# A change to a kernel

A Trainium2 kernel in Tile. Each change is traced through the code before it is run; then its result is given, and at the end why.

## The inputs

From the reference program:

~~~python
D_MODEL = 1024
BATCH = 1
SEQ = 256
DEPTH = 2
GRID_W = 64
Q_BLOCK = 128
HEAD_DIM = 64
ROPE_THETA = 10000.0
RMS_EPS = 1e-6
LN_EPS = 1e-5
A_HEADS = 4
A_KV_HEADS = 2
B_HEADS = 4
NA_WIN_H = 8
NA_WIN_W = 16
C_HEADS = 4
C_NOPE = 64
C_ROPE = 32
C_V = 64
C_Q_RANK = 192
C_KV_RANK = 128
D_CH = 256
CONV_W = 31
N_BRANCH = 4
MIX_W = 256
D_FF = 2816
N_EXPERTS = 8
TOP_K = 2
D_FF_EXPERT = 3584
ALPHA = (2 * DEPTH) ** 0.25
BETA = (8 * DEPTH) ** -0.25
D_IN = ((A_HEADS + 2 * A_KV_HEADS) * HEAD_DIM + 3 * B_HEADS * HEAD_DIM
        + C_Q_RANK + C_KV_RANK + C_ROPE + 2 * D_CH + N_BRANCH * D_MODEL)
kernel_name = 'hybrid_gated_encoder_block'
~~~

The reference program's inputs, by name, type and shape:

~~~text
x: float32 [1, 256, 1024]
ln_in_g: float32 [1024]
ln_in_b: float32 [1024]
w_in: float32 [2, 1024, 6240]
a_q_norm: float32 [2, 64]
a_k_norm: float32 [2, 64]
b_rpb: float32 [2, 4, 15, 31]
c_q_norm: float32 [2, 192]
c_kv_norm: float32 [2, 128]
c_w_uq: float32 [2, 192, 384]
c_w_ukv: float32 [2, 128, 512]
d_conv_w: float32 [2, 31, 1, 256]
d_conv_b: float32 [2, 256]
d_ln_g: float32 [2, 256]
d_ln_b: float32 [2, 256]
w_branch: float32 [2, 4, 256, 1024]
w_out: float32 [2, 1024, 1024]
ln_mix_g: float32 [2, 1024]
ln_mix_b: float32 [2, 1024]
ffn_w1: float32 [1, 1024, 2816]
ffn_w3: float32 [1, 1024, 2816]
ffn_w2: float32 [1, 2816, 1024]
moe_router: float32 [1, 1024, 8]
moe_w1: float32 [1, 8, 1024, 3584]
moe_w3: float32 [1, 8, 1024, 3584]
moe_w2: float32 [1, 8, 3584, 1024]
ln_ffn_g: float32 [2, 1024]
ln_ffn_b: float32 [2, 1024]
~~~

## The kernel

This version passes the check below. Parts that the changes do not touch are left out, as marked.

~~~python
import math
from contextlib import ExitStack, nullcontext
import numpy as np
import concourse.bass as bass
import concourse.tile as tile
from concourse import mybir
from concourse.bass import ds
from concourse.masks import make_identity
F32 = mybir.dt.float32
F32R = mybir.dt.float32r
BF16 = mybir.dt.bfloat16
I32 = mybir.dt.int32
# ... lines 13 to 15 left out
AX = mybir.AxisListType
PSUM = bass.MemoryType.PSUM
D = 1024
S = 256
DEPTH = 2
GRID_W = 64
FF = 2816
NE = 8
FFE = 3584
NU = 42
ALPHA = (2 * DEPTH) ** 0.25
LN_EPS = 1e-5
RMS_EPS = 1e-6
CONV = 31
# ... lines 30 to 38 stand in the diff
    seq = []
    for l in range(DEPTH):
        for c, n in (("A", 2048), ("Bqk", 2048)):
            seq += [((c, l, u), n) for u in range(2)]
        seq.append((("Bv", l, 0), 2048))
        seq += [(("C", l, u), 1408) for u in range(2)]
        seq += [(("glu", l, u), 2048) for u in range(2)]
        for n in range(4):
            seq += [(("gate", l, n, h, u), 2048) for h in range(2) for u in range(2)]
            seq.append((("branch", l, n), 2048))
        seq += [(("out", l, h, u), 2048) for h in range(2) for u in range(2)]
        if l == 0:
            seq += [(("f1", j, u), 2048) for j in range(FF // 256) for u in range(2)]
            seq += [(("f2", j), 2048) for j in range(FF // 256)]
    place, off = {}, 0
    for k, n in seq:
        place[k] = (off, n)
        off += 128 * n
    return place, off
PLACE, PRE = _units()
def trunk(tc, A, out):
    nc = tc.nc
    ctx = ExitStack()
    pool = lambda name, **kw: ctx.enter_context(tc.tile_pool(name=name, **kw))
    cst = pool("cst", bufs=1)
    rawp = pool("raw", bufs=4)
# ... lines 65 to 70 stand in the diff
    sps = pool("sps", bufs=2, space=PSUM)
    trp = pool("trp", bufs=2, space=PSUM)
    def f(ap):
        return ap.bitcast(F32)
    def load_gb(i):
        g = lnp.tile([128, 2 * D], F32, name="gb")
        src = A["lnp"]
        nc.sync.dma_start(g, bass.AP(tensor=src.tensor, offset=src.offset + i * 2 * D, ap=[[0, 128], [1, 2 * D]]))
        return g.rearrange("p (a d) -> p a d", a=2)
    x_in = xp.tile([128, 2, D], F32, name="x")
    for t in range(2):
        nc.sync.dma_start(x_in[:, t], A["x"][t * 128:(t + 1) * 128, :])
    gb0 = load_gb(0)
# ... lines 84 to 91 stand in the diff
        raw = (pool or rawp).tile([128, 2048], F32, name="raw", tag=tag, **({"bufs": bufs} if bufs else {}))
        for i in range(parts):
            c = slice(i * n // parts, (i + 1) * n // parts)
            nc.sync.dma_start(raw[:, c], src[:, c])
        return raw
    def split(raw, n=2048):
        w = Split(n)
        for h in range(2):
            w.half(raw, h)
        return w
    class Split:
# ... lines 103 to 109 stand in the diff
            (eng or nc.vector).tensor_tensor(wl, raw[:, h * self.n:(h + 1) * self.n], f(wh), op=ALU.subtract)
        def half(self, raw, h, eng=None):
            self.high(raw, h)
            self.low(raw, h, eng)
        def at(self, a, n):
            h, a = divmod(a, self.n)
            return [w[:, a:a + n] for w in self.w[h]]
    later, ahead = [], []
    def unit(*key):
        for _ in range(5):
            if later:
                later.pop(0)()
        if ahead:
            ahead.pop(0)()
        off, n = PLACE[key]
        src = A["wpre"]
        return split(fetch(bass.AP(tensor=src.tensor, offset=src.offset + off, ap=[[n, 128], [1, n]]), n=n), n)
    def hilo(hi, lo, src, eng=None):
        nc.scalar.activation(hi, src, AF.Copy)
        (eng or nc.vector).tensor_tensor(lo, src, f(hi), op=ALU.subtract)
    def mm3(ps, ops, start, stop):
        n = len(ops)
        for q, (i, j) in enumerate(((0, 2), (0, 3), (1, 2))):
            for k, o in enumerate(ops):
                nc.tensor.matmul(ps, o[i], o[j], start=start and q == 0 and k == 0, stop=stop and q == 2 and k == n - 1)
    def rsqrt(out, var, scale, eps):
        n = out.shape[-1]
        if scale is None:
            nc.vector.tensor_scalar(out, var, eps, None, op0=ALU.add)
        else:
            nc.vector.tensor_scalar(out, var, scale, eps, op0=ALU.mult, op1=ALU.add)
# ... lines 141 to 152 left out
    def scaled(xn, gb, mean, rs):
        for h in range(2):
            c = slice(h * 512, (h + 1) * 512)
            nc.vector.scalar_tensor_tensor(xn[:, c], xn[:, c], mean, gb[:, 0, c],
                                           op0=ALU.subtract, op1=ALU.mult)
            nc.vector.scalar_tensor_tensor(xn[:, c], xn[:, c], rs, gb[:, 1, c],
                                           op0=ALU.mult, op1=ALU.add)
    class NormOfSums:
        def __init__(self, xn, gb):
            self.xn, self.gb = xn, gb
            self.half = [slice(h * 512, (h + 1) * 512) for h in range(2)]
# ... lines 164 to 185 left out
    class Residual:
        def __init__(self, x, ps, gb):
            self.x, self.ps, self.gb, self.xn, self.st = x, ps, gb, None, {}
        def half(self, t, h):
            c = slice(h * 512, (h + 1) * 512)
            xn = self.xn[:, t, c]
            nc.vector.scalar_tensor_tensor(xn, self.x[t][:, c], ALPHA, self.ps[t][h], op0=ALU.mult, op1=ALU.add)
            nc.vector.bn_stats(self.st[t][:, h], xn)
# ... lines 194 to 204 left out
    def spin(ps, n):
        for _ in range(n):
            nc.tensor.matmul(ps, ident, ident, start=True, stop=True)
    def transposed(t, src, idle=0):
        for j in range(2):
            ps = trp.tile([128, 4, 128], F32, name="tr")
# ... lines 211 to 216 left out
    def gemm_tok(keys, n, by_tile=False):
        ps = [mm.tile([128, 512], F32, name="mm") for _ in range(2)]
        per = 8 // len(keys)
        todo = []
        for u, key in enumerate(keys):
            w = unit(*key)
            todo += [(t, u, w) for t in range(2)]
            if not by_tile:
                part(todo, ps, per, n, False)
                todo = []
        part(sorted(todo, key=lambda a: a[0]), ps, per, n)
        return ps
    def part(todo, ps, per, n, by_tile=True):
        for h in (None,) if by_tile else (0, 1):
            for t, u, w in todo:
                for g in (h,) if h is not None else (0, 1):
                    ops = []
# ... lines 234 to 237 left out
    def gemm_feat(keys):
        ps = [mm.tile([128, 2, 128], F32, name="mm") for _ in range(4)]
        for u, key in enumerate(keys):
            w = unit(*key)
            for h in range(2):
                for b in range(4):
                    ops = []
# ... lines 245 to 258 left out
    def blocks(i, *shapes):
        z, off, out = zp.tile([128, 2048], F32, name="z", tag=f"z{i}"), 0, []
        for p, a, n in shapes:
            out.append(z[:p, off:off + a * n].rearrange("p (a n) -> p a n", a=a))
            off += a * n
        return out
# ... lines 265 to 289 left out
                ptp = trp.tile([128, 2, S], F32, name="tr")
# ... lines 291 to 294 left out
            yp = trp.tile([128, S], F32, name="tr")
# ... lines 296 to 299 left out
    def mixer(l, xs, gb):
        x = []
        with tc.tile_pool(name=f"mix{l}", bufs=1, reuse_waits="tile") as mp:
            with tc.manual_schedule() if l == 0 else nullcontext():
                pa = [mm.tile([128, 512], F32, name="mm") for _ in range(2)]
# ... lines 305 to 344 left out
                ps = trp.tile([128, 3, 128], F32, name="tr")
# ... lines 346 to 359 left out
            pc = gemm_tok([("C", l, 0), ("C", l, 1)], 352)
# ... lines 361 to 371 left out
                ps = trp.tile([128, 3, 128], F32, name="tr")
# ... lines 373 to 383 left out
                pq = mm.tile([128, 512], F32, name="mm")
                pk = mm.tile([128, 512], F32, name="mm")
# ... lines 386 to 409 left out
                    ps = trp.tile([128, 4, 128], F32, name="tr")
# ... lines 411 to 437 left out
            for n in range(4):
# ... lines 439 to 444 left out
                        ps = trp.tile([128, S], F32, name="tr")
# ... lines 446 to 455 left out
                        ps = trp.tile([128, S], F32, name="tr")
# ... lines 457 to 462 left out
                gate = []
                for h in range(2):
                    pg = gemm_tok([("gate", l, n, h, 0), ("gate", l, n, h, 1)], 512)
                    g = mp.tile([128, 2, 512], F32, name="gate", bufs=3)
# ... lines 467 to 478 left out
                for t in range(2):
                    for h in range(2):
                        ps = mm.tile([128, 512], F32, name="mm")
                        ops = []
# ... lines 483 to 485 left out
                        mm3(ps, ops, True, True)
                        c = slice(h * 512, (h + 1) * 512)
                        if n == 0:
                            nc.vector.tensor_tensor(merged[:, t, c], ps, gate[h][:, t], op=ALU.mult)
                        else:
                            nc.vector.tensor_tensor(gate[h][:, t], ps, gate[h][:, t], op=ALU.mult)
                            nc.vector.tensor_tensor(merged[:, t, c], merged[:, t, c], gate[h][:, t], op=ALU.add)
# ... lines 493 to 496 left out
    def swiglu(fp, ps):
        s = fp.tile([128, 256], F32, name="fs", bufs=2)
        nc.scalar.activation(s, ps[:, 0:256], AF.Silu)
        nc.vector.tensor_tensor(s, ps[:, 256:512], s, op=ALU.mult)
        return s
    def ffn(xs, gb):
        with tc.tile_pool(name="ffn", bufs=1, reuse_waits="tile") as fp:
            x = []
            for t in range(2):
                x.append(xs(t))
                transposed(t, x[t], 2)
            gt = gb()
            nj = FF // 256
            hh, hl = [], []
            z, = blocks(0, (128, 4, 512))
            for j in range(nj):
                ps = gemm_tok([("f1", j, 0), ("f1", j, 1)], 512)
                tr = trp.tile([128, 2, S], F32, name="tr")
                for t in range(2):
                    s = swiglu(fp, ps[t])
                    for i in range(2):
                        nc.tensor.transpose(tr[:, i, t * 128:(t + 1) * 128], s[:, i * 128:(i + 1) * 128], ident)
                if j < 2:
                    a, b = (z[:, i].bitcast(F32R).rearrange("p (t s) -> p t s", t=2) for i in (2 * j, 2 * j + 1))
                else:
                    a = fp.tile([128, 2, S], F32R, name="hh", bufs=nj - 2)
                    b = fp.tile([128, 2, S], F32R, name="hl", bufs=nj - 2)
                hilo(a, b, tr)
                hh.append(a)
                hl.append(b)
            po = [[mm.tile([128, 512], F32, name="mm") for _ in range(2)] for _ in range(2)]
            def second(j, t, w, k):
                tt = slice(t * 128, (t + 1) * 128)
                for h in range(2):
                    mm3(po[t][h], [(hh[j][:, k, tt], hl[j][:, k, tt], *w.at(k * D + h * 512, 512))],
                        j == 0 and k == 0, j == nj - 1 and k == 1)
            for j in range(nj - 2):
                w = unit("f2", j)
                for k, t in ((0, 0), (0, 1), (1, 0), (1, 1)):
                    second(j, t, w, k)
            ws = [(j, unit("f2", j)) for j in (nj - 2, nj - 1)]
            for t in range(2):
                for j, w in ws:
# ... lines 540 to 596 stand in the diff
            top = ep.tile(sh, F32, name="top")
            idx = ep.tile([128, 2, 8], U32, name="idx")
# ... lines 599 to 605 stand in the diff
                    ps = trp.tile([128, 4, 128], F32, name="tr")
                    for i in range(4):
                        k = 4 * j + i
                        nc.tensor.transpose(ps[:, i], x[t][:, k * 128:(k + 1) * 128], ident)
                    copies[j](xT[:, t, 4 * j:4 * j + 4], ps)
                for j in range(2):
# ... lines 612 to 618 stand in the diff
                lg = ep.tile([128, NE], F32, name="lg", bufs=2)
                nc.scalar.activation(lg, lp, AF.Copy)
                return lg
            def two(t, lg):
                nc.vector.max(top[:, t], lg)
                nc.vector.max_index(idx[:, t], top[:, t], lg)
                nc.vector.tensor_tensor(oh2[:, t], iota[:, None, 0:NE].to_broadcast([128, 2, NE]),
                                        idx[:, t, 0:2, None].to_broadcast([128, 2, NE]), op=ALU.is_equal)
                nc.vector.tensor_tensor(selb[:, t], oh2[:, t, 0], oh2[:, t, 1], op=ALU.add)
                if t:
                    nc.tensor.matmul(pp[:, 1], tri[:, 1], selb[:, 0], start=True, stop=False)
                nc.tensor.matmul(pp[:, t], tri[:, 0], selb[:, t], start=t == 0, stop=True)
# ... lines 631 to 843 stand in the diff
                for t in range(2):
                    for h in range(2):
                        c = norms[t].finish(h)
                        nc.sync.dma_start(out[t * 128:(t + 1) * 128, c], acc[t][:, c])
    def first(t):
        if t == 0:
            st_in[:] = [stats(x_in[:, i]) for i in range(2)]
        scaled(x_in[:, t], gb0, *st_in[t])
        return x_in[:, t]
    st_in = []
    xs = first
# ... lines 855 to 859 left out
    ctx.close()
def _halves(n):
    return np.concatenate([np.arange(0, n, 2), np.arange(1, n, 2)])
def _constants():
    def table(rot):
        t = np.arange(S)
# ... lines 866 to 869 left out
        ang = np.concatenate([row[:, None] * inv, col[:, None] * inv], axis=-1).astype(np.float32)
        return np.cos(ang).astype(np.float32), np.sin(ang).astype(np.float32)
    kc = np.zeros((128, K_N), np.float32)
    for rot, c0, s0 in ((64, K_CA, K_SA), (32, K_CC, K_SC)):
        cos, sin = table(rot)
        for t in range(2):
            r = slice(t * 128, (t + 1) * 128)
            kc[:, c0 + t * rot:c0 + (t + 1) * rot] = np.concatenate([cos[r], cos[r]], axis=1)
            kc[:, s0 + t * rot:s0 + (t + 1) * rot] = np.concatenate([-sin[r], sin[r]], axis=1)
    kc[:, K_IO:K_IO + 128] = np.arange(128, dtype=np.float32)[None, :]
    return kc
def _layout(inp):
# ... lines 882 to 889 left out
    for key, (off, n) in PLACE.items():
        kind = key[0]
        if kind in ("A", "Bqk", "C", "glu"):
            _, l, u = key
            rows = w_in[l, u * 512:(u + 1) * 512]
            if kind == "A":
                blk = rows[:, colA]
            elif kind == "C":
# ... lines 898 to 900 left out
        elif kind == "Bv":
            blk = w_in[key[1]][:, 1024:1280]
        elif kind == "gate":
            _, l, b, h, u = key
            c = 2144 + b * D + h * 512
            blk = w_in[l, u * 512:(u + 1) * 512, c:c + 512]
        elif kind == "branch":
            blk = w_br[key[1], key[2]]
            if key[2] == 0:
                blk = blk[np.concatenate([h * 64 + np.arange(64) for h in (0, 2, 1, 3)])]
        elif kind == "out":
            _, l, h, u = key
            blk = w_out[l, u * 512:(u + 1) * 512, h * 512:(h + 1) * 512]
        elif kind == "f1":
            _, j, u = key
            r, c = slice(u * 512, (u + 1) * 512), slice(j * 256, (j + 1) * 256)
            blk = np.concatenate([f1[r, c], f3[r, c]], axis=1)
        else:
            blk = f2[key[1] * 256:(key[1] + 1) * 256]
# ... lines 920 to 931 stand in the diff
    cvw, cvb = np.asarray(inp["d_conv_w"]), np.asarray(inp["d_conv_b"])
    dg, db = np.asarray(inp["d_ln_g"]), np.asarray(inp["d_ln_b"])
    for l in range(DEPTH):
        for h in range(4):
            sm[l, :, h * 64:(h + 1) * 64] = aq[l]
        for h in range(2):
            sm[l, :, 256 + h * 64:256 + (h + 1) * 64] = ak[l]
        sm[l, :, SM_CQ] = cq[l, :128]
        sm[l, :64, SM_CQ + 1] = cq[l, 128:]
        sm[l, :, SM_CKV] = ckv[l]
        for c in range(2):
            r = slice(c * 128, (c + 1) * 128)
# ... lines 944 to 955 left out
    rows = S // GRID_W
    tok = np.arange(S)
# ... lines 958 to 962 left out
    bias = np.full((DEPTH, 4, S, S), -1.0e30, np.float32)
    qi, ki = np.nonzero(ok)
    bias[:, :, qi, ki] = rpb[:, :, dr[qi, ki], dc[qi, ki]]
    biasB = bias.reshape(DEPTH, 4, 2, 128, S).transpose(0, 1, 3, 2, 4)
    lnp = np.stack([np.stack([np.asarray(inp[n + "_g"])[l] if l is not None else np.asarray(inp[n + "_g"]),
                              np.asarray(inp[n + "_b"])[l] if l is not None else np.asarray(inp[n + "_b"])])
                    for n, l in (("ln_in", None), ("ln_mix", 0), ("ln_ffn", 0), ("ln_mix", 1), ("ln_ffn", 1))]).reshape(-1, 2 * D)
    router = np.asarray(inp["moe_router"])[0].reshape(8, 128, NE).transpose(1, 0, 2)
    arrays = {"x": np.asarray(inp["x"])[0], "wpre": wpre, "wmoe": wmoe, "sm": sm, "cw": cw, "biasB": biasB,
              "lnp": lnp, "router": router, "kc": _constants()}
    return {k: np.ascontiguousarray(v) for k, v in arrays.items()}
def kernel(**inputs):
# ... lines 975 to 980 left out
    out = nc.dram_tensor("y", (S, D), F32, kind="ExternalOutput").ap()
# ... lines 982 to 984 left out
    return r.results[0]["y"].reshape(1, S, D)
~~~

## The check

Each version is built for the chip and then run in the instruction-level simulator with its race detector on. The run must end, and the outputs must be finite and agree with the reference within bounds. A version can fail by a data race, a semaphore race, a deadlock, NaN or inf, wrong values, a read of memory that it has not written, or a refusal by the build. The simulator fills memory that was never written with NaN and refuses most reads of bytes that still belong to an earlier tile. Tile gives a tile its slot at its first write; tiles of one tag take their slots in the order in which the code first writes them, while other ready work may be reordered; a deadlock over slots is found when the kernel is built. The race detector takes semaphore waits and drains, with what follows from them, as order. Queue order serves between TensorE's matmuls and transposes, except in the row-tile case below; on another engine it does not order a compute instruction's write after an earlier compute instruction's read, whatever the distance. It also counts as data races, when nothing orders them, two engines on one PSUM bank and 32-partition quadrant, reads included; two matmuls from different row tiles of one tiling mode into one bank and quadrant; and two Pool instructions in which different Q7 cores both read or both write the same 16 partitions, the cores being counted from each operand's start partition. A wait on an engine's compute instruction covers its earlier compute instructions. Most reads of SBUF or PSUM bytes last written under another tensor's name are refused, padding included.

## Change 1, to the kernel above

~~~diff
--- before.py
+++ after.py
@@ -30,9 +30,8 @@
 PAD = CONV // 2
 CAP = 128
 NZ = 7
-LAG = 2
 NW = 5
-NR2 = 2
+NR2 = 1
 SM_G, SM_CQ, SM_CKV, SM_CW, SM_CB, SM_LG, SM_LB, SM_N = 0, 384, 386, 387, 449, 451, 453, 455
 K_CA, K_SA, K_CC, K_SC, K_IO, K_N = 0, 128, 256, 320, 384, 512
 def _units():
@@ -65,6 +64,7 @@
     wp = pool("w", bufs=NW)
     xp = pool("x", bufs=2)
     lnp = pool("ln", bufs=1)
+    xhp = pool("xhl", bufs=1)
     zp = pool("z", bufs=1)
     small = pool("small", bufs=2)
     mm = pool("mm", bufs=4, space=PSUM)
@@ -84,8 +84,8 @@
     iota = cst.tile([128, 128], F32, name="iota")
     ident = cst.tile([128, 128], F32, name="ident")
     make_identity(nc, ident)
-    xh = cst.tile([128, 2, 8, 128], F32R, name="xh")
-    xl = cst.tile([128, 2, 8, 128], F32R, name="xl")
+    xh = xhp.tile([128, 2, 8, 128], F32R, name="xh")
+    xl = xhp.tile([128, 2, 8, 128], F32R, name="xl")
     nhalf = cst.tile([128, 16], F32, name="nhalf")
     nc.vector.memset(nhalf, -0.5)
     def fetch(src, pool=None, tag="raw", bufs=None, n=2048, parts=1):
@@ -103,7 +103,8 @@
         def __init__(self, n=2048):
             self.n, self.w = n // 2, []
         def high(self, raw, h):
-            self.w.append([wp.tile([128, 1024], F32R, name=k)[:, :self.n] for k in ("wh", "wl")])
+            w = wp.tile([128, 2, 1024], F32R, name="w")
+            self.w.append([w[:, i, :self.n] for i in range(2)])
             nc.scalar.activation(self.w[h][0], raw[:, h * self.n:(h + 1) * self.n], AF.Copy)
         def low(self, raw, h, eng=None):
             wh, wl = self.w[h]
@@ -540,57 +541,82 @@
                     for k in range(2):
                         second(j, t, w, k)
             return Residual(x, po, gt)
-    order = []
-    for j in range(FFE // 256 + LAG):
-        order += [2 * j, 2 * j + 1] * (j < FFE // 256) + [28 + j - LAG] * (j >= LAG)
     moe_raw = []
+    PE = mybir.EngineType.PE
     def moe_fetch(n):
-        return fetch(A["wmoe"][0, order[n]], zp, f"z{n}")
+        return fetch(A["wmoe"][0, n], zp, f"z{n}")
+    def second_tasks(b):
+        nk = FFE // 128
+        seq = []
+        if b == 1:
+            for k in range(nk):
+                seq += [(k, h, 0, (k + 2 * h) % 4) for h in range(2)]
+        elif b == 2:
+            for k in range(nk):
+                seq += [(k, h, r, (r + 2 * (h + k)) % 4) for h in range(2) for r in range(2)]
+        elif b == 3:
+            for k in range(0, nk, 2):
+                seq += [(k, 0, 0, 0), (k, 0, 1, 1), (k, 0, 2, 2), (k, 1, 2, 3),
+                        (k + 1, 0, 0, 0), (k, 1, 0, 1), (k, 1, 1, 2), (k + 1, 0, 1, 3),
+                        (k + 1, 1, 1, 0), (k + 1, 1, 0, 1), (k + 1, 0, 2, 2), (k + 1, 1, 2, 3)]
+        else:
+            for k in range(nk):
+                seq += [(k, h, r, r) for h in range(2) for r in range(4)]
+        at = {}
+        for i, (k, h, r, q) in enumerate(seq):
+            at.setdefault((h, q), []).append(i)
+        first = {v[0] for v in at.values()}
+        last = {v[-1] for v in at.values()}
+        return [(*t, i in first, i in last) for i, t in enumerate(seq)]
+    TASKS = {b: second_tasks(b) for b in range(1, 5)}
+    BINS = {b: [[next(r for _, h_, r, q_, _, _ in TASKS[b] if (h_, q_) == (h, q)) for q in range(4)] for h in range(2)]
+            for b in TASKS}
     def moe(xs, gb):
         with tc.tile_pool(name="moe", bufs=1, reuse_waits="tile") as ep:
-            nj = FFE // 256
             src = A["wmoe"]
             ready = {}
             count = [0]
-            places = [(zp, f"z{n}", None) for n in range(NZ)] + [(rawp, "raw", None)] * 4 + [(ep, "raw2", NR2)] * NR2
-            first_places = list(places)
+            places = [(zp, f"z{n}", None) for n in range(NZ)] + [(rawp, "raw", None)] * 4
+            places += [(xhp, "xh", None), (xhp, "xl", None)]
+            places += [(wp, "w", None)] * NW + [(ep, "raw2", NR2)] * NR2
+            early = NZ + 4
+            first_places = [p for p in places]
             places[1:1] = [(lnp, "gb", None), (xp, "x", None)]
             ring = len(places)
-            def prefetch(i, p, tag, n):
-                ready[0, order[i]] = fetch(src[0, order[i]], p, tag, n)
+            order = []
+            for e in range(NE):
+                order += [(e, n) for n in range(8)] + [(e - 1, n) for n in (40, 41) if e]
+                order += [(e, n) for n in range(8, 40)]
+                order += [(e, n) for n in (40, 41) if e == NE - 1]
+            nxt = [0]
+            def fetch_next():
+                n = nxt[0]
+                nxt[0] += 1
+                e, i = order[n]
+                if n < NZ:
+                    ready[e, i] = moe_raw[n]
+                elif n < len(first_places):
+                    ready[e, i] = fetch(src[e, i], *first_places[n])
+                else:
+                    if places[count[0] % ring][1] == "gb" and n > len(order) - 40:
+                        count[0] += 1
+                    ready[e, i] = fetch(src[e, i], *places[count[0] % ring], parts=2 if n >= len(order) - 2 else 1)
+                    count[0] += 1
             def block(e, i):
-                if (e, i) in ready:
-                    return ready.pop((e, i))
-                late = e * NU + order.index(i) - NE * NU
-                if places[count[0] % ring][1] == "gb" and late > -36:
-                    count[0] += 1
-                raw = fetch(src[e, i], *places[count[0] % ring], parts=2 if late >= -2 else 1)
-                count[0] += 1
-                return raw
-            for n in range(NZ, ring - 2):
-                prefetch(n, *first_places[n])
-            prefetch(len(first_places), ep, "ey", None)
-            for n in range(NZ):
-                ready[0, order[n]] = moe_raw[n]
-            first_parts = []
-            steps = [(e, i) for e in range(NE) for i in order]
-            raws, parts = {}, {}
-            def high(n, h):
-                if h == 0:
-                    raws[n], parts[n] = block(*steps[n]), Split()
-                parts[n].high(raws[n], h)
-            def low(n, h, eng=None):
-                parts[n].low(raws[n], h, eng)
-            def half(q, eng=None):
-                high(q // 2, q % 2)
-                low(q // 2, q % 2, eng)
+                while (e, i) not in ready:
+                    fetch_next()
+                return ready.pop((e, i))
+            for n in range(early):
+                fetch_next()
             rt = ep.tile([128, 8, NE], F32, name="rt")
             nc.sync.dma_start(rt, A["router"])
             tri = ep.tile([128, 2, 128], BF16, name="tri")
             nc.vector.memset(tri, 1.0)
             nc.gpsimd.affine_select(tri[:, 0], tri[:, 0], pattern=[[1, 128]], compare_op=ALU.is_gt, fill=0.0,
                                     base=0, channel_multiplier=-1)
-            xT = ep.tile([128, 2, 8, 128], F32, name="rxT", tag="xe")
+            zero = ep.tile([128, 512], BF16, name="zero")
+            nc.vector.memset(zero, 0.0)
+            xT = ep.tile([128, 2, 8, 128], F32, name="rxT", tag="ey")
             sh = [128, 2, NE]
             pos = ep.tile(sh, F32, name="pos")
             selb = ep.tile(sh, BF16, name="selb")
@@ -599,7 +625,6 @@
             oh2 = ep.tile([128, 2, 2, NE], F32, name="oh2")
             pp = sps.tile([128, 2, NE], F32, name="s")
             x, lps = [], []
-            flat = lambda a, t: a[:, t].rearrange("p k c -> p (k c)")
             def logits(t, copies):
                 lps.append(sps.tile([NE, 128], F32, name="s"))
                 for j in range(2):
@@ -612,7 +637,7 @@
                     for k in range(4 * j, 4 * j + 4):
                         nc.tensor.matmul(lps[t], rt[:, k], xT[:, t, k], start=k == 0, stop=k == 7)
             def by_token(t):
-                lgT = ep.tile([NE, 128], F32, name="lgT", tag="fs", bufs=2)
+                lgT = ep.tile([NE, 128], F32, name="lgT", tag="fs", bufs=4)
                 nc.scalar.activation(lgT, lps[t], AF.Copy)
                 lp = trp.tile([128, NE], F32, name="tr")
                 nc.tensor.transpose(lp, lgT, ident[0:NE, 0:NE])
@@ -631,213 +656,278 @@
             def place(t):
                 nc.vector.scalar_tensor_tensor(pos[:, t], pp[:, t], 1.0, selb[:, t], op0=ALU.add, op1=ALU.mult)
             def places_of(e, off, oh=None, ts=(0, 1)):
-                oh = ep.tile([128, 2, 256], F32R, name="ohe") if oh is None else oh
+                oh = ep.tile([128, 2, 128], F32, name="oh", bufs=2) if oh is None else oh
                 for t in ts:
-                    for i in range(2):
-                        nc.vector.tensor_scalar(oh[:, t, i * 128:(i + 1) * 128], iota, off + 1.0,
-                                                pos[:, t, e + i:e + i + 1], op0=ALU.add, op1=ALU.is_equal)
+                    nc.vector.tensor_scalar(oh[:, t], iota, off + 1.0, pos[:, t, e:e + 1], op0=ALU.add, op1=ALU.is_equal)
                 return oh
-            pw = mm.tile([128, 512], F32, name="mm")
+            def gather(oh):
+                xe = ep.tile([128, 8, 128], F32, name="xe", bufs=2)
+                for j in range(2):
+                    ps = trp.tile([128, 4, 128], F32, name="tr")
+                    for i in range(4):
+                        k = 4 * j + i
+                        for t in range(2):
+                            nc.tensor.matmul(ps[:, i], x[t][:, k * 128:(k + 1) * 128], oh[:, t], start=t == 0, stop=t == 1)
+                    if j:
+                        nc.scalar.activation(xe[:, 4:8], ps, AF.Copy)
+                    else:
+                        nc.vector.tensor_copy(xe[:, 0:4], ps)
+                return xe
             scopy = lambda dst, src: nc.scalar.activation(dst, src, AF.Copy)
+            most = ep.tile([128, 1], F32, name="most")
+            mosti = ep.tile([128, 1], I32, name="mosti")
+            arm = ep.tile([128, NE], F32, name="arm")
+            armi = ep.tile([128, NE], I32, name="armi")
+            cnt = ep.tile([128, NE], F32, name="cnt")
             region = ExitStack()
             region.enter_context(tc.manual_schedule())
-            half(0)
             for t in range(2):
                 xs.begin(t)
-            high(0, 1)
-            high(1, 0)
             x.append(xs(0))
             x.append(xs(1))
-            scopy(flat(xh, 0), x[0])
             logits(0, (scopy, scopy))
             lg0 = by_token(0)
             logits(1, (scopy, nc.vector.tensor_copy))
-            nc.vector.tensor_tensor(flat(xl, 0), x[0], f(flat(xh, 0)), op=ALU.subtract)
             two(0, lg0)
-            spin(pw[:, 0:128], 2)
             place(0)
             oh = places_of(0, 0, ts=(0,))
-            scopy(flat(xh, 1), x[1])
             lg1 = by_token(1)
-            low(0, 1)
-            spin(pw[:, 0:128], 2)
             two(1, lg1)
-            spin(pw[:, 0:128], 2)
             place(1)
             places_of(0, 0, oh, (1,))
-            nc.vector.tensor_tensor(flat(xl, 1), x[1], f(flat(xh, 1)), op=ALU.subtract)
-            low(1, 0)
-            for q in range(3, NW):
-                half(q)
+            pc = sps.tile([128, NE], F32, name="s")
             for t in range(2):
-                nc.scalar.mul(x[t], x[t], ALPHA)
+                nc.tensor.matmul(pc, tri[:, 1], selb[:, t], start=t == 0, stop=t == 1)
+            nc.vector.tensor_copy(cnt, pc)
+            nc.vector.tensor_scalar(arm, cnt, 32.5, None, op0=ALU.is_gt)
+            for c in (64.5, 96.5):
+                nc.vector.scalar_tensor_tensor(arm, cnt, c, arm, op0=ALU.is_gt, op1=ALU.add)
+            nc.vector.tensor_copy(armi, arm)
+            nc.vector.tensor_reduce(most, cnt, axis=AX.X, op=ALU.max)
+            nc.vector.tensor_copy(mosti, most)
+            xe = gather(oh)
             gate = ep.tile(sh, F32, name="egate")
             w2 = ep.tile([128, 2], F32, name="rw2")
             w1 = ep.tile([128, 2], F32, name="rw1")
-            acc = x
             sums = ep.tile([128, 2, 2], F32, name="sums")
-            def weights(*_):
-                nc.vector.tensor_scalar(w1, w2, 1.0, None, op0=ALU.add)
-                nc.vector.reciprocal(w1, w1)
-                nc.vector.tensor_tensor(w2, w2, w1, op=ALU.mult)
-                for t in range(2):
-                    nc.vector.tensor_scalar(gate[:, t], oh2[:, t, 0], w1[:, t:t + 1], None, op0=ALU.mult)
-                    nc.vector.scalar_tensor_tensor(gate[:, t], oh2[:, t, 1], w2[:, t:t + 1], gate[:, t],
-                                                   op0=ALU.mult, op1=ALU.add)
-            def gather(xe, oh, ks):
-                for k in ks:
-                    ps = mm.tile([128, 2, 256], F32, name="mm")
-                    for b, a in enumerate((xh, xl)):
-                        for t in range(2):
-                            nc.tensor.matmul(ps[:, b], a[:, t, k], oh[:, t], start=t == 0, stop=t == 1)
-                    if k % 2:
-                        nc.scalar.activation(xe[:, k], ps, AF.Copy)
-                    else:
-                        nc.vector.tensor_copy(xe[:, k], ps)
-            new_xe = lambda: ep.tile([128, 8, 2, 256], F32R, name="xe")
+            acc = [ep.tile([128, D], F32, name="acc", bufs=2) for _ in range(2)]
+            nc.vector.tensor_tensor(w2, top[:, :, 1], top[:, :, 0], op=ALU.subtract)
+            nc.scalar.activation(w2, w2, AF.Exp)
+            nc.vector.tensor_scalar(w1, w2, 1.0, None, op0=ALU.add)
+            nc.vector.reciprocal(w1, w1)
+            nc.vector.tensor_tensor(w2, w2, w1, op=ALU.mult)
+            for t in range(2):
+                nc.vector.tensor_scalar(gate[:, t], oh2[:, t, 0], w1[:, t:t + 1], None, op0=ALU.mult)
+                nc.vector.scalar_tensor_tensor(gate[:, t], oh2[:, t, 1], w2[:, t:t + 1], gate[:, t],
+                                               op0=ALU.mult, op1=ALU.add)
+            for t in range(2):
+                nc.scalar.mul(acc[t], x[t], ALPHA)
+            region.close()
+            _, sel = nc.values_load_multi_w_load_instructions(armi[0:1, 0:NE], engines=[PE], min_val=0, max_val=3)
+            over = nc.values_load(mosti[0:1, 0:1], min_val=0, max_val=S)
             class Expert:
                 def __init__(self, e, oh, xe, inner=False):
                     self.e, self.oh, self.xe, self.inner = e, oh, xe, inner
-                    self.s0 = (e % 2) * 128
-                    self.ps, self.s, self.h, self.py = {}, {}, {}, None
-                def first(self, j, u, w):
-                    if u == 0:
-                        self.ps[j] = mm.tile([128, 512], F32, name="mm")
-                    c = slice(self.s0, self.s0 + 128)
-                    for h in range(2):
-                        ops = []
-                        for i in range(2 * h, 2 * h + 2):
-                            k = 4 * u + i
-                            ops.append((self.xe[:, k, 0, c], self.xe[:, k, 1, c], *w.at(i * 512, 512)))
-                        mm3(self.ps[j], ops, u == 0 and h == 0, u == 1 and h == 1)
-                def act(self, j):
-                    self.s[j] = swiglu(ep, self.ps.pop(j))
-                def turn(self, j):
-                    s = self.s.pop(j)
-                    tr = trp.tile([128, 2, 128], F32, name="tr")
-                    for i in range(2):
-                        nc.tensor.transpose(tr[:, i], s[:, i * 128:(i + 1) * 128], ident)
-                    h = ep.tile([128, 2, 2, 128], F32R, name="eh", bufs=3)
-                    hilo(h[:, 0], h[:, 1], tr)
-                    self.h[j] = h
-                def turn_places(self):
-                    tr = trp.tile([128, 2, 128], F32, name="tr")
-                    for t in range(2):
-                        nc.tensor.transpose(tr[:, t], f(self.oh[:, t, self.s0:self.s0 + 128]), ident)
-                    self.ohT = (zp if self.inner else ep).tile([128, 2, 128], F32R, name="ohT",
-                                                               tag=f"z{NZ - 1}" if self.inner else "ohT")
-                    nc.scalar.activation(self.ohT, tr, AF.Copy)
-                def second(self, j, w):
-                    if j == 0:
-                        self.py = [sps.tile([128, 512], F32, name="s") for _ in range(2)]
-                    h = self.h.pop(j)
-                    for k in range(2):
-                        for half in range(2):
-                            mm3(self.py[half], [(h[:, 0, k], h[:, 1, k], *w.at(k * D + half * 512, 512))],
-                                j == 0 and k == 0, j == nj - 1 and k == 1)
+                    self.ps, self.s, self.tr, self.h, self.w, self.py = {}, {}, {}, {}, {}, None
+                def blocks(self, *ns):
+                    for n in ns:
+                        if self.inner:
+                            self.w[n] = fetch(src[self.e, n], zp, f"z{n % NZ}")
+                        else:
+                            self.w[n] = block(self.e, n)
+                def arms(self, *fns):
+                    if self.inner:
+                        for fn in fns:
+                            fn(4)
+                    else:
+                        def body(b):
+                            for fn in fns:
+                                fn(b)
+                        v = sel[self.e]
+                        with tc.If(v < 2) as c:
+                            with tc.If(v < 1) as d:
+                                body(1)
+                            with d.Else():
+                                body(2)
+                        with c.Else():
+                            with tc.If(v < 3) as d:
+                                body(3)
+                            with d.Else():
+                                body(4)
+                def quad_places(self, q):
+                    self.ps[q] = [mm.tile([128, 512], F32, name="mm") for _ in range(4 if q < 3 else 2)]
+                def quad(self, q, lo=0, hi=8):
+                    def products(b):
+                        for k in range(lo, hi):
+                            if q < 3:
+                                w = self.w[8 * q + k]
+                                todo = [(self.ps[q][r][32 * c:32 * c + 32], r, w[:, c * 512:(c + 1) * 512])
+                                        for r in range(b) for c in range(4)]
+                            else:
+                                w = self.w[24 + k // 2]
+                                o = k % 2 * 1024
+                                todo = []
+                                for r in range(b):
+                                    for c in range(2):
+                                        g = 2 * (r % 2) + c
+                                        todo.append((self.ps[q][r // 2][32 * g:32 * g + 32], r,
+                                                     w[:, o + c * 512:o + (c + 1) * 512]))
+                            for ps, r, wc in todo:
+                                nc.tensor.matmul(ps, self.xe[:, k, 32 * r:32 * r + 32], wc, start=k == 0, stop=k == 7)
+                            if k == 0:
+                                if q == 3 and b % 2:
+                                    nc.tensor.matmul(self.ps[q][b // 2][64:128], zero[:, 0:64], zero, start=True, stop=True)
+                                for r in range(b, 4) if q < 3 else range((b + 1) // 2, 2):
+                                    nc.tensor.matmul(self.ps[q][r], zero[:, 0:128], zero, start=True, stop=True)
+                    return products
+                def act(self, q):
+                    self.s[q] = []
+                    for ps in self.ps.pop(q):
+                        s = ep.tile([128, 256], F32, name="fs", bufs=4)
+                        nc.scalar.activation(s, ps[:, 0:256], AF.Silu)
+                        nc.vector.tensor_tensor(s, ps[:, 256:512], s, op=ALU.mult)
+                        self.s[q].append(s)
+                def turn_places(self, q):
+                    self.tr[q] = [trp.tile([128, 2, 2, 128], F32, name="tr") for _ in range(2 if q < 3 else 1)]
+                def turn(self, q):
+                    for r, s in enumerate(self.s[q]):
+                        for i in range(2):
+                            nc.tensor.transpose(self.tr[q][r // 2][:, r % 2, i], s[:, i * 128:(i + 1) * 128], ident)
+                def turned(self, q):
+                    self.s.pop(q)
+                    self.h[q] = []
+                    for i, tr in enumerate(self.tr.pop(q)):
+                        h = ep.tile([128, 2, 2, 128], F32, name="eh", bufs=4)
+                        if i:
+                            nc.vector.tensor_copy(h, tr)
+                        else:
+                            nc.scalar.activation(h, tr, AF.Copy)
+                        self.h[q].append(h)
+                def second_places(self):
+                    self.py = [sps.tile([128, 512], F32, name="s") for _ in range(2)]
+                def second(self, q):
+                    def products(b):
+                        n = 8 if q < 3 else 4
+                        for k, half, r, g, first, last in TASKS[b]:
+                            if not 8 * q <= k < 8 * q + n:
+                                continue
+                            c, f_ = k // 2 % 4, k % 2
+                            if q < 3:
+                                i, cc = r, 32 * c
+                            else:
+                                i, cc = r // 2, 32 * (2 * (r % 2) + c)
+                            w = self.w[28 + k // 2]
+                            o = f_ * D + half * 512
+                            nc.tensor.matmul(self.py[half][32 * g:32 * g + 32],
+                                             self.h[q][i // 2][:, i % 2, f_, cc:cc + 32], w[:, o:o + 512],
+                                             start=first, stop=last)
+                    return products
+                def where_places(self):
+                    self.wtr = trp.tile([128, 2, 2, 128], F32, name="tr")
+                def where(self, b):
+                    for half in range(2):
+                        for t in range(2):
+                            for g in range(4):
+                                r = BINS[b][half][g]
+                                nc.tensor.matmul(self.wtr[32 * g:32 * g + 32, half, t], self.oh[:, t, 32 * r:32 * r + 32],
+                                                 ident, start=True, stop=True)
+                def wheres(self):
+                    self.ohT = (xhp if self.inner else ep).tile([128, 2, 2, 128], F32R, name="ohT",
+                                                                tag="xl" if self.inner else "ohT")
+                    nc.scalar.activation(self.ohT, self.wtr, AF.Copy)
                 def evacuate(self):
-                    inner = self.inner
-                    self.y = ep.tile([128, 2, D], F32R, name="ey", tag="raw2" if inner else "ey", **({"bufs": NR2} if inner else {}))
+                    self.y = (xhp if self.inner else ep).tile([128, 2, D], F32R, name="ey", tag="xh" if self.inner else "ey")
                     for h in range(2):
                         c = slice(h * 512, (h + 1) * 512)
                         hilo(self.y[:, 0, c], self.y[:, 1, c], self.py[h])
                 def add(self, *parts):
                     for t, h in parts or ((0, 0), (0, 1), (1, 0), (1, 1)):
                         c = slice(h * 512, (h + 1) * 512)
-                        ps = mm.tile([128, 512], F32, name="mm")
-                        nc.tensor.matmul(ps, self.ohT[:, t], self.y[:, 0, c], start=True, stop=False)
-                        nc.tensor.matmul(ps, self.ohT[:, t], self.y[:, 1, c], start=False, stop=True)
+                        ps = trp.tile([128, 512], F32, name="tr")
+                        nc.tensor.matmul(ps, self.ohT[:, h, t], self.y[:, 0, c], start=True, stop=False)
+                        nc.tensor.matmul(ps, self.ohT[:, h, t], self.y[:, 1, c], start=False, stop=True)
                         nc.vector.scalar_tensor_tensor(acc[t][:, c], ps, gate[:, t, self.e:self.e + 1], acc[t][:, c],
                                                        op0=ALU.mult, op1=ALU.add, accum_out=sums[:, t, h:h + 1])
-            xe = new_xe()
-            nc.vector.tensor_tensor(w2, top[:, :, 1], top[:, :, 0], op=ALU.subtract)
-            nc.scalar.activation(w2, w2, AF.Exp)
-            gather(xe, oh, range(8))
-            weights()
-            region.close()
-            pc = sps.tile([128, NE], F32, name="s")
-            for t in range(2):
-                nc.tensor.matmul(pc, tri[:, 1], selb[:, t], start=t == 0, stop=t == 1)
-            most = ep.tile([128, 1], F32, name="most")
-            nc.vector.tensor_reduce(most, pc, axis=AX.X, op=ALU.max)
-            mosti = ep.tile([128, 1], I32, name="mosti")
-            nc.vector.tensor_copy(mosti, most)
-            over = nc.values_load(mosti[0:1, 0:1], min_val=0, max_val=S)
-            after = {}
-            def at(n, fn, *args):
-                after.setdefault(n, []).append((fn, args))
-            def next_pair(e):
-                box[0] = (places_of(e, 0), None)
-            def next_xe(ks):
-                o, x2 = box[0]
-                if x2 is None:
-                    x2 = new_xe()
-                    box[0] = (o, x2)
-                gather(x2, o, ks)
-            box = [None]
-            ex, done = {}, NW
-            n0 = len(order)
             with tc.manual_schedule():
-                for n, (e, i) in enumerate(steps):
-                    if n % n0 == 0:
-                        if e % 2 == 0 and e:
-                            oh, xe = box[0]
-                        ex[e] = Expert(e, oh, xe)
-                        at(n + 4, ex[e].turn_places) if e == 0 else None
-                        if e:
-                            p = ex.pop(e - 1)
-                            for q, a in enumerate(((0, 0), (0, 1), (1, 0), (1, 1))):
-                                at(n + 1 + q, p.add, a)
-                            at(n + 4, ex[e].turn_places)
-                        if e % 2 and e + 1 < NE:
-                            at(n + 8, next_pair, e + 1)
-                            at(n + n0 - 3, next_xe, (0, 1, 2))
-                            at(n + n0 - 2, next_xe, (3, 4, 5))
-                            at(n + n0 - 1, next_xe, (6, 7))
-                    x_ = ex[e]
-                    if i < 28:
-                        x_.first(i // 2, i % 2, parts.pop(n))
-                        if i % 2:
-                            x_.act(i // 2)
-                            at(n + (2 if i < 27 else 1), x_.turn, i // 2)
-                    else:
-                        x_.second(i - 28, parts.pop(n))
-                        if i == NU - 1:
-                            x_.evacuate()
-                    if i == 28 + nj - 3:
-                        for fn, args in after.pop(n, ()):
-                            fn(*args)
-                    end = min(done + 2, 2 * n + 2 + NW, 2 * len(steps), 2 * n + 6 if (e, i) == (NE - 1, 26) else 9999)
-                    while done < end:
-                        half(done)
-                        done += 1
-                    for fn, args in after.pop(n, ()):
-                        fn(*args)
-                    if n == len(steps) - 20:
+                last = None
+                for e in range(NE + 1):
+                    x_ = None
+                    if e < NE:
+                        x_ = Expert(e, oh, xe)
+                        x_.blocks(*range(8))
+                        x_.quad_places(0)
+                        x_.arms(x_.quad(0))
+                    if last:
+                        last.blocks(40, 41)
+                        last.arms(last.second(3))
+                        last.evacuate()
+                    if e == NE:
+                        break
+                    x_.act(0)
+                    if e + 1 < NE:
+                        oh = places_of(e + 1, 0)
+                    x_.blocks(*range(8, 16))
+                    x_.quad_places(1)
+                    x_.turn_places(0)
+                    x_.arms(x_.quad(1))
+                    x_.turn(0)
+                    x_.turned(0)
+                    x_.act(1)
+                    if last:
+                        last.add()
+                    x_.second_places()
+                    x_.blocks(*range(16, 24), *range(28, 32))
+                    x_.quad_places(2)
+                    x_.turn_places(1)
+                    x_.arms(x_.quad(2), x_.second(0))
+                    x_.turn(1)
+                    x_.turned(1)
+                    x_.act(2)
+                    if e + 1 < NE:
+                        xe = gather(oh)
+                    x_.blocks(*range(24, 28), *range(32, 36))
+                    x_.quad_places(3)
+                    x_.turn_places(2)
+                    x_.arms(x_.quad(3), x_.second(1))
+                    x_.turn(2)
+                    x_.turned(2)
+                    x_.act(3)
+                    x_.blocks(*range(36, 40))
+                    x_.turn_places(3)
+                    x_.where_places()
+                    x_.turn(3)
+                    x_.turned(3)
+                    x_.arms(x_.where, x_.second(2))
+                    x_.wheres()
+                    if e == NE - 1:
                         gt = gb()
-                ex[NE - 1].add((0, 0), (0, 1))
+                    last = x_
+                last.add((0, 0), (0, 1))
                 with tc.If(over > CAP):
-                    for g in range(0, NE, 2):
-                        oh, xe = places_of(g, CAP), new_xe()
-                        gather(xe, oh, range(8))
-                        for e in (g, g + 1):
-                            x_ = Expert(e, oh, xe, inner=True)
-                            x_.turn_places()
-                            for i in order:
-                                w = split(fetch(src[e, i], zp, f"z{i % (NZ - 1)}"))
-                                if i < 28:
-                                    x_.first(i // 2, i % 2, w)
-                                    if i % 2:
-                                        x_.act(i // 2)
-                                        x_.turn(i // 2)
-                                else:
-                                    x_.second(i - 28, w)
-                            x_.evacuate()
-                            x_.add()
+                    for e in range(NE):
+                        oh = places_of(e, CAP)
+                        x_ = Expert(e, oh, gather(oh), inner=True)
+                        x_.where_places()
+                        x_.where(4)
+                        x_.wheres()
+                        x_.second_places()
+                        for q in range(4):
+                            x_.quad_places(q)
+                            for k in range(8 if q < 3 else 4):
+                                x_.blocks(8 * q + k)
+                                x_.quad(q, *((k, k + 1) if q < 3 else (2 * k, 2 * k + 2)))(4)
+                            x_.act(q)
+                            x_.turn_places(q)
+                            x_.turn(q)
+                            x_.turned(q)
+                            x_.blocks(*range(28 + 4 * q, 28 + 4 * q + (4 if q < 3 else 2)))
+                            x_.second(q)(4)
+                        x_.evacuate()
+                        x_.add()
             with tc.manual_schedule():
                 norms = [NormOfSums(acc[t], gt) for t in range(2)]
                 norms[0].spread(sums[:, 0])
-                ex[NE - 1].add((1, 0), (1, 1))
+                last.add((1, 0), (1, 1))
                 norms[1].spread(sums[:, 1])
                 for t in range(2):
                     norms[t].gain()
@@ -920,12 +1010,13 @@
         kt = blk.shape[0] // 128
         wpre[off:off + 128 * n] = blk.reshape(kt, 128, -1).transpose(1, 0, 2).reshape(-1)
     m1, m3, m2 = (np.asarray(inp[k])[0] for k in ("moe_w1", "moe_w3", "moe_w2"))
-    nj = FFE // 256
     wmoe = np.empty((NE, NU, 128, 2048), np.float32)
-    g = wmoe[:, :28].reshape(NE, nj, 2, 128, 4, 2, 256)
+    g = wmoe[:, :24].reshape(NE, 3, 8, 128, 4, 2, 256)
+    g3 = wmoe[:, 24:28].reshape(NE, 4, 128, 2, 2, 2, 256)
     for i, m in enumerate((m1, m3)):
-        g[:, :, :, :, :, i, :] = m.reshape(NE, 2, 4, 128, nj, 256).transpose(0, 4, 1, 3, 2, 5)
-    wmoe[:, 28:] = m2.reshape(NE, nj, 2, 128, D).transpose(0, 1, 3, 2, 4).reshape(NE, nj, 128, 2048)
+        g[:, :, :, :, :, i] = m[:, :, :3072].reshape(NE, 8, 128, 3, 4, 256).transpose(0, 3, 1, 2, 4, 5)
+        g3[:, :, :, :, :, i] = m[:, :, 3072:].reshape(NE, 4, 2, 128, 2, 256).transpose(0, 1, 3, 2, 4, 5)
+    wmoe[:, 28:] = m2.reshape(NE, 14, 2, 128, D).transpose(0, 1, 3, 2, 4).reshape(NE, 14, 128, 2048)
     sm = np.zeros((DEPTH, 128, SM_N), np.float32)
     aq, ak = np.asarray(inp["a_q_norm"])[:, hv], np.asarray(inp["a_k_norm"])[:, hv]
     cq, ckv = np.asarray(inp["c_q_norm"]), np.asarray(inp["c_kv_norm"])
~~~

### Trace

1. Hunks in order.
- `LAG` removed; `NR2` 2 to 1 (tag "raw2").
- New pool `xhp`, bufs=1; `xh`, `xl` move into it (tags "xh", "xl", 8192 B per partition each).
- `Split.high`: one tile "w" [128,2,1024] (8192 B, 5 slots) replaces "wh" and "wl".
- `moe_fetch` loads blocks 0..6 into z0..z6; new tables `TASKS`, `BINS`.
- `places` gains "xh", "xl", five "w"; new `order`, `fetch_next`, `block`.
- New tile `zero`; `xT` to tag "ey"; `lgT` bufs 4.
- `places_of` and `gather` become fp32, one expert each, PSUM from `trp`.
- `cnt`, `arm`, `armi` give `sel`; `acc` becomes its own tiles.
- `Expert`: 32-column matmuls into mm, sps, trp, under nested `tc.If` arms.
- New expert loop and overflow branch; new host layout of `wmoe`.

2. Ring size. `first_places` has 7 + 4 + 2 + 5 + 1 = 19 entries. With "gb" and "x" inserted, ring = 21: index 0 z0, 1 gb, 2 x, 3..8 z1..z6, 9..12 raw, 13 xh, 14 xl, 15..19 w, 20 raw2. Fetch n ≥ 19 uses count n − 19, until the skips near the end.

3. Expert 0, fetch by fetch. `order` is (0,0)..(0,39), so n = block number. `early` fetches 0..10. `blocks(8..15)` fetches 11..15 into xh, xl, w, w, w. Does a block wait on a slot whose holder is still needed?
- `blocks(*range(16, 24), *range(28, 32))` fetches all of 16..31, as `block` loops over `fetch_next`.
- 16, 17 go to w, 18 to raw2, 19 to z0 (block 0, read in quad 0), 20 to gb, 21 to x, 22..27 to z1..z6, 28..31 to raw.
- The four raw slots held blocks 7..10, read by quads 0 and 1, which precede. Sixteen live blocks fit.
- Next 32..35 go to xh, xl, w, w. The w slots held 13..17; 13 and 14 were read in quad 1. 36..38 take w after 15, 16, 17, and 39 takes raw2 after 18, all read by quad 2.

4. Tag "x". The pool has 2 slots. The tokens `x[t]` occupy one slot if `xn` is one [128,2,D] tile as `self.xn[:, t, c]` indicates; its allocation is left out. In the passing code `acc = x` kept it alive throughout while one ring place used the other slot. Now `x` is read by every `gather`, including the overflow branch, so it still lives through all the ring's fetches and one slot remains for one place. Block 21 needs the earlier residual's slot, released after `xs`.

5. Steady state. Expert 1 starts at n = 40: (1,0)..(1,7) are n 40..47, reusing the places of n 19..26. Blocks 19..23 were read in quad 2 and 24..26 in quad 3 of expert 0, both earlier in program order. (0,40), (0,41) are n 48, 49 and follow n 27 (quad 3) and 28 (second(0)). `blocks(8..15)`, n 50..57, follow 29..36: second(0), (1), (2), all done. `blocks(16..23, 28..31)` spans n 58..73, sixteen entries, following n 37..52: 37..39 second(2), 40..47 quad 0, 48, 49 `last.second(3)`, 50..52 quad 1. 74..77 follow 53..56 and 78..81 follow 57 (quad 1) and 58..60 (quad 2). Every predecessor is consumed earlier. The raw and w places rotate within their tags, 4 of 4 and 5 of 5, which preserves this.

6. Last expert and "gb". len(order) = 336; the skip starts at n > 296. Index 1 falls at n = 20 + 21m: 293 is the last use, then 314 is skipped. n = 293: expert 7 starts at 40 + 6·42 = 292, so it is (7,1), read in quad 0, long before `gt = gb()`. After the skips the distance shrinks to 20, still above the 16 needed. `early` and `moe_raw` assume `moe_fetch` runs for NZ entries; that call is left out.

7. mm slots. `quad_places(0)` takes all 4; `act(0)` releases them before quad 1 writes. `add` and `gather` moved to `trp`, so nothing else asks for mm. Is every bank fully written in each arm? For q < 3 and b = 1, r = 0 writes four quadrants of bank 0, and `zero` matmuls fill banks 1..3. For q = 3: b = 1 writes ps[0][0:64], zero fills [64:128] and ps[1]; b = 3 writes ps[0] whole and ps[1][0:64], zero fills [64:128]; b = 2 fills ps[1] by `range(1, 2)`. `act` reads written bytes in every arm.

8. Accumulation flags. Each group owns one bank × quadrant, and the Trainium skill, PSUM page, states that groups in different quadrants of a bank are independent. `TASKS` marks first and last per (half, g). For b = 1, g = (k + 2h) % 4 with r = 0 splits k over four quadrants; `where` puts the same one-hot rows in all four, so `add` sums them. For b = 2, g = (r + 2(h + k)) % 4 keeps r = g % 2 constant. For b = 3, half 0 has bins r = 0, 1, 2, 1 and half 1 has 1, 0, 1, 2; each (k, half, r) appears once per pair: half 0, k: 0, 1, 2; k+1: 0, 1, 2; half 1 likewise. All eight bins are started by k ≤ 3, inside second(0).

9. Indices. In `second`, k = 8q + 2c + f gives hidden columns (4q + c)·256 + 128f = 128k, and `w[28 + k // 2]` at `f_ * D` holds the same rows. For q = 3, k = 24..27 gives c = 12 % 4 = 0, then 1, matching g = 2(r % 2) + c. Host layout g is (e, q, k, p, c, i, 256) at block 8q + k; g3 is block 24 + k//2, offset (k % 2)·1024 + 512c. Both agree with `quad`.

10. trp slots, 2. `turn_places(3)` takes one and `where_places` one; `turned(3)` frees the first, `wheres` the second. `last.add()` and `gather` come after `turned`. Each tile is 2048 B, one bank. The copies in `turned` and `gather` by ScalarE and VectorE read different tiles.

11. SBUF tags. "eh" with 4 slots: h[0] (2) lives until second(0), which follows `turned(0)` and precedes `turned(1)`; h[3] (1) lives to `last.second(3)` in the next expert's iteration, before its `turned(0)`. "fs" holds 4. "oh": the next one-hot is written while the current one awaits `where`, 2 slots. "ohT": `last.add()` precedes the next `wheres`. "ey": `xT` ends after the logits; each y is read by `add` before the next `evacuate`. sps: `pp`, `lps[1]` end before or while `pc` is taken; `second_places` follows `last.evacuate`.

12. Overflow branch. `last.ohT` and `last.y` are still needed after the If, so the inner ones use "xl" and "xh", whose last blocks were consumed. Inner fetch tags: 28..31 % 7 = 0..3, distinct, and quad blocks are consumed one at a time. The zero matmuls do not run for b = 4. Tiles in arms are allocated outside and first written inside; the Trainium skill does not say how the builder treats this.

13. Space. The moe pool: ey 8 KiB, raw2 8, acc 8, xe 8, eh 8, fs 4, oh 2, ohT 2, zero 1, about 50 KiB. Before: xe 16, raw2 16, ey 8, eh 6, fs 2, ohe 2, ohT 1, about 51 KiB. No growth. All matmul operands are fp32 with fp32, bf16 with bf16 or F32R with F32R; outputs start at 0/32/64/96 and all use row tile 0, so queue order serves. `armi` is written before the load; eight PE registers plus `over`.

14. Weighing. No slot cycle, unwritten read or index mismatch follows from the printed lines. The riskiest new access is `act` reading mm banks written only within If arms, closed by the `zero` matmuls at `k == 0`; the remaining risk is builder handling of first writes in arms. A pass is forecast.

Verdict before the run: it passes the check (chance of passing: 66 in 100).

### Result

The version passed the check. It also gave the right result on a Trainium2 chip.

## Why change 1 passed

A near version read memory that it had not written, or went out of bounds:

~~~text
RuntimeError: Attempt to read data for psum tensor mm_5622 (id: 264) accessed memory that's potentially conflicting with
  - mm_5286 (line 219, 
~~~

From that version to this one (the hunks that bear on the fault; 7 others are left out):

~~~diff
--- before.py
+++ after.py
@@ -615,4 +615,6 @@
             nc.gpsimd.affine_select(tri[:, 0], tri[:, 0], pattern=[[1, 128]], compare_op=ALU.is_gt, fill=0.0,
                                     base=0, channel_multiplier=-1)
+            zero = ep.tile([128, 512], BF16, name="zero")
+            nc.vector.memset(zero, 0.0)
             xT = ep.tile([128, 2, 8, 128], F32, name="rxT", tag="ey")
             sh = [128, 2, NE]
@@ -762,4 +775,9 @@
                             for ps, r, wc in todo:
                                 nc.tensor.matmul(ps, self.xe[:, k, 32 * r:32 * r + 32], wc, start=k == 0, stop=k == 7)
+                            if k == 0:
+                                if q == 3 and b % 2:
+                                    nc.tensor.matmul(self.ps[q][b // 2][64:128], zero[:, 0:64], zero, start=True, stop=True)
+                                for r in range(b, 4) if q < 3 else range((b + 1) // 2, 2):
+                                    nc.tensor.matmul(self.ps[q][r], zero[:, 0:128], zero, start=True, stop=True)
                     return products
                 def act(self, q):
~~~

The weak place is `act`, which stands outside the arms and reads every tile of `self.ps.pop(q)` whole: `ps[:, 0:256]` and `ps[:, 256:512]` on 128 partitions. In `quad`, arm b writes only tiles `r in range(b)`. An expert with at most 96 tokens leaves 4 − b of the four mm tiles untouched for q < 3. For q = 3 it leaves `self.ps[q][1]` untouched when b is 1 or 2, and for odd b it also leaves partitions 64:128 of `self.ps[q][b // 2]` untouched.

The `if k == 0:` block closes these gaps. Matmuls of `zero` with `start=True, stop=True` fill `range(b, 4)`, or `range((b + 1) // 2, 2)` and the `[64:128]` half. They target banks or quadrants that no open group uses, and the Trainium skill, PSUM page, states that groups in different quadrants of one bank are independent.

The near version had no `zero` tile and no such matmuls. Its message shows the rule, which the check states: most reads of bytes that still belong to an earlier tile are refused. `mm_5622` was read while its bytes likely belonged to `mm_5286`, whose line matches the `ps` of `gemm_tok`. The reader is not named; it is likely the Silu of expert 0's `act(0)`. Whether those stale rows would reach the output on a chip is not run.

The trace in hindsight. No step's conclusion is found false. The opening of step 8, that each group owns one bank × quadrant, is too broad: it holds for the products of `quad` (not its `zero` matmuls, which span several quadrants) and for `second`, while in `gather` and `where` several groups share a bank × quadrant, each closed before the next one there starts, so nothing is lost. Step 7 decided it, by listing which mm banks and partitions the products write and which the `zero` matmuls fill; step 14 named that access as the riskiest. The recount holds: ring 21, 336 fetches, last "gb" use at n = 293, pool 49 KiB against 51 KiB. Step 4 rested on the left-out allocation of `xn`, and step 6 on the left-out `moe_fetch` calls. The result settles both, and the doubt of step 12 for this kernel: the build accepts its tiles first written inside `tc.If` arms. It does not show which arms ran, or whether the `over > CAP` branch ran.

To carry over. When matmuls move into run-time arms that write a varying part of a PSUM tile and the reader stays outside the arms, list for each arm the banks and partitions written and compare them with the full extent read.
